# A change to a kernel

A Trainium2 kernel in raw Bass. Each change is traced through the code before it is run; then its result is given, and at the end why.

## The inputs

From the reference program:

~~~python
D_MODEL = 1024
BATCH = 1
SEQ = 2048
DEPTH = 1
DEC_BATCH = 8
DEC_SEQ = 16
PAST_LEN = 1024
CHUNK = 64
D_MIX = D_MODEL
D_A = D_MIX // 2
A_GROUPS = 4
A_GROUP_DIM = D_A // A_GROUPS
GMLP_CHUNK = 128
D_B = D_MIX - D_A
B_HEADS = 8
B_HEAD_DIM = D_B // B_HEADS
CONV_WIDTH = 4
LRU_C = 8.0
N_GROUPS = 4
EXPERTS_PER_GROUP = 8
N_EXPERTS = N_GROUPS * EXPERTS_PER_GROUP
TOP_K_INNER = 2
D_EXPERT = D_MODEL // 2
MOE_BLOCK = 128
EPS = 1e-6
kernel_name = "hymba_gmlp_rglru_hier_moe_stream_step"
~~~

The reference program's inputs, by name, type and shape:

~~~text
x_prompt: float32 [1, 2048, 1024]
x_sample: float32 [8, 16, 1024]
state_conv: float32 [1, 8, 3, 512]
state_rglru: float32 [1, 8, 512]
norm1_g: float32 [1, 1024]
w_in: float32 [1, 1024, 2048]
gmlp_ln_g: float32 [1, 512]
gmlp_ln_b: float32 [1, 512]
gmlp_w_s: float32 [1, 4, 128, 128]
gmlp_b_s: float32 [1, 4, 128]
conv_w: float32 [1, 4, 512]
conv_b: float32 [1, 512]
lru_w_a: float32 [1, 8, 64, 64]
lru_b_a: float32 [1, 8, 64]
lru_w_x: float32 [1, 8, 64, 64]
lru_b_x: float32 [1, 8, 64]
lru_lambda: float32 [1, 512]
w_out: float32 [1, 1024, 1024]
norm2_g: float32 [1, 1024]
router_group_w: float32 [1, 1024, 4]
router_group_b: float32 [1, 4]
router_expert_w: float32 [1, 1024, 32]
router_expert_b: float32 [1, 32]
expert_w_gate: float32 [1, 32, 1024, 512]
expert_w_up: float32 [1, 32, 1024, 512]
expert_w_down: float32 [1, 32, 512, 1024]
final_norm_g: float32 [1024]
~~~

## The kernel

This version passes the check below. Parts that the changes do not touch are left out, as marked.

~~~python
from contextlib import ExitStack
import concourse.bass as bass
from concourse import mybir
ALU = mybir.AluOpType
ACT = mybir.ActivationFunctionType
AX = mybir.AxisListType
F32 = mybir.dt.float32
U32 = mybir.dt.uint32
I32 = mybir.dt.int32
BF16 = mybir.dt.bfloat16
P = 128
D = 1024
KD = D // P
DA = 512
NC = DA // P
GT = 2
G = GT * P
SEQ = 2048
NPG = SEQ // G
STREAMS, FRAMES = 8, 16
NTOK = SEQ + STREAMS * FRAMES
NTILE = NTOK // P
TAPS = 4
NG, EPG = 4, 8
NE = NG * EPG
DE = 512
KE = DE // P
SIZES = (180, 156, 140, 132, 128)
CH = SIZES[0]
HF = CH // 2
CPE = -(-NTOK // CH)
SLOTS = CPE * CH
TMIN = 66
NW = NE + 1
EPS = 1e-6
GELU_C = 0.7978845608028654
BANKS = 8
BANK = 512
N_PAD = 96
RG = 4
# ... lines 41 to 51 left out
    def bank(self, seg, job):
        return self.where[seg, job][0]
    def before(self, seg, it, job):
        b, u = self.where[seg, job]
        return it * self.per[seg][b] + (self.first[seg][b] + u)
# ... lines 57 to 66 left out
PAIRS = range(KD // 2)
JOBS = PsumJobs([
# ... lines 69 to 79 left out
def squares(g, what, t):
    if what == "in":
        if isinstance(g, int) and g == 0:
            return t
        return (g - 1) * 2 * GT + GT + t
    if isinstance(g, int) and g >= NPG - 1:
        return (NPG - 1) * 2 * GT + GT + 1 + (g - NPG + 1) * GT + t
    return g * 2 * GT + 2 * GT + t
def hymba_step(nc, a):
    with ExitStack() as ctx:
        def sb(name, shape, dt=F32):
            return ctx.enter_context(nc.sbuf_tensor(name, shape, dt))
        def sem(name):
            return ctx.enter_context(nc.semaphore(name))
        acc = nc.dram_tensor("acc_rows", [NTOK, D], F32).ap()
        h2_rows = nc.dram_tensor("h2_rows", [NTOK, D], F32).ap()
        table = nc.dram_tensor("slot_table", [NE * SLOTS + CH, 2], U32).ap()
# ... lines 97 to 101 left out
        xa, xr = rows_m[:, 0], rows_m[:, 1]
# ... lines 103 to 105 left out
        h2 = catT.rearrange("p k n -> p (k n)").rearrange("p (t d) -> p t d", t=GT)
# ... lines 107 to 114 left out
        g1b = sb("g1b", [P, D])
        g2b = sb("g2b", [P, D])
# ... lines 117 to 122 left out
        rw = sb("rw", [P, KD, NG + NE])
        rb = sb("rb", [P, NG + NE])
        ident = sb("ident", [P, P])
        before = sb("before", [P, P], BF16)
# ... lines 127 to 136 left out
        mhalf = sb("mhalf", [P, NC])
        pad = sb("pad", [P, N_PAD])
        ssq = sb("ssq", [P, RG])
        rstd = sb("rstd", [P, RG])
# ... lines 141 to 177 left out
        idx_out = sb("idx_out", [HF, 2, 2], U32)
        idx_nx = sb("idx_nx", [HF, 2, 2], U32)
        idx_y = sb("idx_y", [HF, 2, 2], U32)
# ... lines 181 to 187 left out
        part = gate_m[0:HF, 0:2].rearrange("p a b c -> p (a b c)").rearrange("p (h d) -> p h d", h=2)
        yfin = gate_m[0:HF, 2:4].rearrange("p a b c -> p (a b c)").rearrange("p (h d) -> p h d", h=2)
# ... lines 190 to 198 left out
        ysb = w_out[0:HF, o:o + 2 * D].rearrange("p (h d) -> p h d", h=2)
        o += 2 * D
        junk = w_out[0:HF, o:o + D]
        tinit = aT.rearrange("p a b -> p (a b)")[:, 0:2 * CH].bitcast(U32).rearrange("p (n t) -> p n t", t=2)
        ps = [ctx.enter_context(nc.psum_tensor(f"ps{b}", [P, BANK], F32)) for b in range(BANKS)]
# ... lines 204 to 236 left out
        h2_ready = [sem(f"h2_ready{t}") for t in range(GT)]
# ... lines 238 to 251 left out
        plan_ready = sem("plan_ready")
        w_loaded = [[sem(f"w_loaded{i}{x}") for x in ("gu", "d")] for i in range(2)]
        ix_loaded = sem("ix_loaded")
        xg_loaded = sem("xg_loaded")
        sg_ready = sem("sg_ready")
        nx_loaded = sem("nx_loaded")
        io_ready = sem("io_ready")
        part_loaded = sem("part_loaded")
        part_stored = sem("part_stored")
        iy_ready = sem("iy_ready")
        ysq_ready = sem("ysq_ready")
        yms_ready = sem("yms_ready")
        yrs_ready = sem("yrs_ready")
        yfin_ready = sem("yfin_ready")
        y_stored = sem("y_stored")
        moe_carry = sem("moe_carry")
        fg_loaded = sem("fg_loaded")
        def wait(eng, s, value):
            if not (isinstance(value, int) and value <= 0):
                eng.wait_ge(s, value)
        def wait_full(eng, seg, it, job):
            eng.wait_ge(psum_full[JOBS.bank(seg, job)], JOBS.before(seg, it, job) + 1)
            return ps[JOBS.bank(seg, job)]
        def wait_free(eng, seg, it, job):
            wait(eng, psum_read[JOBS.bank(seg, job)], JOBS.before(seg, it, job))
            return ps[JOBS.bank(seg, job)]
        def wait_out(eng, seg, it, job):
            eng.wait_ge(psum_read[JOBS.bank(seg, job)], JOBS.before(seg, it, job) + 1)
        def full(seg, job):
            return psum_full[JOBS.bank(seg, job)]
        def read(seg, job):
            return psum_read[JOBS.bank(seg, job)]
        pads = iter(range(N_PAD))
        def carry(eng):
            n = next(pads)
            return eng.tensor_tensor(pad[:, n:n + 1], mhalf[:, 0:1], mhalf[:, 0:1], ALU.mult)
        N_CONST = 12
        def size_ends(eng):
            return [0] + [eng.value_load(plan[0:1, 2 * P + k:2 * P + k + 1], min_val=2 * k + 2, max_val=P - 2)
                          for k in range(len(SIZES))]
        def pair(bank, size):
            return bank[:, 0:2 * CH].rearrange("p (k n) -> p k n", n=CH)[:, :, 0:size]
        block = ctx.enter_context(nc.Block())
        @block.sync
        def _(sp):
            def load_x(g, t, dst, s):
                sp.dma_start(dst[:, t], a["x"].rearrange("(n p) d -> n p d", p=P)[bass.ds(g * GT + t, 1)]
                             .rearrange("a p d -> p (a d)")).then_inc(s[t], 16)
            for t in range(GT):
                load_x(0, t, xa, xa_loaded)
            sp.dma_start(g1b[:], a["norm1_g"].broadcast_to([P, D])).then_inc(g1_loaded, 16)
            early = [
                (cw[:], a["conv_w"]), (cb[:], a["conv_b"]), (lam[:], a["lam"]),
# ... lines 305 to 307 left out
            for dst, src in early:
                sp.dma_start(dst, src).then_inc(conv_loaded, 16)
            win = a["w_in"].rearrange("(k p) n -> p k n", p=P)
            def load_w(lo):
                sp.dma_start(w_in_v[:, :, lo:lo + DA], win[:, :, lo:lo + DA]).then_inc(w1_loaded[lo // DA], 16)
# ... lines 313 to 320 left out
            small = [
                (lngb[:], a["ln_g"].broadcast_to([P, DA])), (lnbb[:], a["ln_b"].broadcast_to([P, DA])),
                (bsb[:], a["b_s"].rearrange("a (g t) -> a g t", g=NC).broadcast_to([P, NC, P])),
                (wsT[:], a["w_sT"].rearrange("g s t -> s g t")),
                (g2b[:], a["norm2_g"].broadcast_to([P, D])),
                (rb[:], a["router_b"].broadcast_to([P, NG + NE])),
                (rw[:, :, 0:NG], a["router_gw"].rearrange("(p k) n -> p k n", p=P)),
                (rw[:, :, NG:NG + NE], a["router_ew"].rearrange("(p k) n -> p k n", p=P)),
            ]
            for dst, src in small:
                sp.dma_start(dst, src).then_inc(const_dma, 16)
            load_w(3 * DA)
            for s in range(STREAMS):
                r = slice(FRAMES * s, FRAMES * (s + 1))
# ... lines 335 to 344 left out
            for q in range(4):
                sp.dma_start(tv[q], tinit[0:NE * CPE // 4].rearrange("p n t -> p (n t)")).then_inc(table_ready, 16)
            sp.dma_start(table[NE * SLOTS:].rearrange("(a n) c -> a (n c)", a=1),
                         tinit[0:1].rearrange("p n t -> p (n t)")).then_inc(table_ready, 16)
            sp.dma_start(w_out_v, a["w_out"].rearrange("(k p) n -> p k n", p=P)).then_inc(const_w2, 16)
            def rows(dst, g, t):
                n = g * GT + t
                return dst[0:NTOK].rearrange("(n p) d -> n p d", p=P)[bass.ds(n, 1)].rearrange("a p d -> p (a d)")
            def group(seg, it, g, nxt, tiles):
                for t in range(nxt):
                    if t == 0:
                        wait_full(sp, seg, it, "xT3")
                    load_x(g + 2, t, xa, xa_loaded)
                for t in range(tiles):
                    wait_out(sp, seg, it, f"o{t}1")
                    sp.dma_start(rows(acc, g, t), xr[:, t]).then_inc(acc_stored[t], 16)
                for t in range(tiles):
                    sp.wait_ge(h2_ready[t], g + 1)
                    sp.dma_start(rows(h2_rows, g, t), h2[:, t]).then_inc(h2_stored[t], 16)
            def next_xr(seg, it, g, tiles):
                for t in range(tiles):
                    sp.wait_ge(h2_stored[t], 16 * g)
                    sp.wait_ge(acc_stored[t], 16 * g)
                    load_x(g, t, xr, xr_loaded)
# ... lines 369 to 385 left out
                sp.dma_start(a["conv_s"][:, c], xbs[:, c, :, FRAMES:FRAMES + TAPS - 1]).then_inc(state_out, 16)
            sp.wait_ge(h_ready, NPG + 1)
            sp.dma_start(a["h_s"], h0s[:]).then_inc(state_out, 16)
            wait_full(sp, "last", 0, "u1")
            def gate_up(e, i):
                for dst, src in ((wg_e[i], a["w_gate"]), (wu_e[i], a["w_up"])):
                    sp.dma_start(dst.rearrange("p k f -> p (k f)"), src.rearrange("e (p k) f -> e p (k f)", p=P)[bass.ds(e, 1)]
                                 .rearrange("a p n -> p (a n)")).then_inc(w_loaded[i][0], 16)
            def down(e, i):
                sp.dma_start(wd_e[i], a["w_down"].rearrange("e (f p) d -> e p f d", p=P)[bass.ds(e, 1)]
                             .rearrange("a p f d -> p (a f) d")).then_inc(w_loaded[i][1], 16)
            gate_up(0, 0)
            down(0, 0)
            group("last", 0, NPG, 0, 1)
            sp.wait_ge(xn_ready, GT * NPG + 1)
            sp.dma_start(g1b[:], a["final_g"].broadcast_to([P, D])).then_inc(fg_loaded, 16)
            sp.wait_ge(acc_stored[0], 16 * (NPG + 1))
            sp.wait_ge(h2_stored[0], 16 * (NPG + 1))
            wait_out(sp, "plan", 0, "plan")
            chunks = sp.value_load(plan[0:1, 2 * P + len(SIZES) - 1:2 * P + len(SIZES)], min_val=2 * len(SIZES), max_val=P - 2)
            def expert(q):
                return sp.value_load(plan[0:1, bass.ds(q, 1)], min_val=0, max_val=NE - 1)
# ... lines 408 to 410 left out
            with sp.Fori(2, chunks, 2) as q:
                for i in range(2):
                    e = expert(q + i)
                    wait_full(sp, "chunk", q + i - 2, f"gu{KE - 1}")
                    gate_up(e, i)
                    wait_full(sp, "chunk", q + i - 2, f"y{KD // 2 - 1}")
                    down(e, i)
            sp.wait_ge(state_out, 16 * (NC + 4))
# ... lines 419 to 423 left out
        def _(pool):
            def made(ins, s=const_pool):
                ins.then_inc(s, 1)
            pool.nop().then_inc(pay_free, 1)
            nc.gpsimd.memset(ident[:], 0.0).then_inc(pool_link, 1)
            nc.gpsimd.memset(before[:], 1.0).then_inc(pool_link, 1)
            nc.gpsimd.memset(mhalf[:], -0.5).then_inc(pool_link, 1)
            nc.gpsimd.memset(each[:], 1.0).then_inc(pool_link, 1)
            pool.wait_ge(pool_link, 4)
            made(nc.gpsimd.affine_select(out=ident[:], in_=ident[:], compare_op=ALU.not_equal, fill=1.0, base=0,
# ... lines 434 to 463 left out
            def scatter(n, t):
                pool.wait_ge(slot_ready, n + 1)
                carry(pool)
                for k in range(2):
                    pool.indirect_dma_start(table, bass.IndirectOffsetOnAxis(ap=slot[:, t, k:k + 1], axis=0),
                                            pay[:, t, k, :], None).then_inc(scattered, 16)
            def group(g, tiles, prev, ahead):
                for t in range(tiles):
                    pool.wait_ge(var_ready, g * GT + t + 1)
                    carry(pool)
                    nc.gpsimd.tensor_scalar(vrs[:, t], vmv[:, t, :, 1], EPS, None, ALU.add).then_inc(vrs_link, 1)
                    pool.wait_ge(vrs_link, g * GT + t + 1)
                    nc.gpsimd.tensor_tensor(vrs[:, t], vrs[:, t], mhalf[:], ALU.pow).then_inc(vrs_ready, 1)
                for t in range(ahead):
                    root(t, squares(g + 1, "in", t))
                for t in range(prev):
                    scatter((g - 1) * GT + t, t)
                for t in range(tiles):
                    root(GT + t, squares(g, "x1", t))
                if prev:
                    pool.wait_ge(scattered, 16 * 2 * GT * g)
                    pool.nop().then_inc(pay_free, 1)
# ... lines 486 to 492 left out
            pool.wait_ge(scattered, 16 * 2 * NTILE)
            def load_index_at(row, dst, s):
                pool.dma_start(dst[:], table[bass.ds(row, CH)].rearrange("(p h) c -> p h c", h=2)).then_inc(s, 16)
            def gather():
                for h in range(2):
                    pool.indirect_dma_start(xg[:, h, :], None, h2_rows,
                                            bass.IndirectOffsetOnAxis(ap=idx_in[:, h, 0:1], axis=0),
                                            bounds_check=NTOK - 1, oob_is_err=False).then_inc(xg_loaded, 16)
            load_index_at(0, idx_in, ix_loaded)
            load_index_at(0, idx_nx, nx_loaded)
# ... lines 503 to 509 left out
            chunks = pool.value_load(plan[0:1, 2 * P + len(SIZES) - 1:2 * P + len(SIZES)], min_val=2 * len(SIZES), max_val=P - 2)
            def load_index(q, dst, s):
                row = pool.value_load(plan[0:1, bass.ds(q + P, 1)], min_val=0, max_val=NE * SLOTS)
                load_index_at(row, dst, s)
            def carried(n):
                pool.wait_ge(moe_carry, n)
                carry(pool).then_inc(moe_carry, 1)
            pool.wait_ge(xg_loaded, 32)
            load_index(1, idx_in, ix_loaded)
            pool.wait_ge(ix_loaded, 32)
            wait_full(pool, "pre", 0, "xT3")
            gather()
            for h in range(2):
                pool.dma_start(idx_y[:, h, :], table[0:CH].rearrange("(p h) c -> p h c", h=2)[:, h, :]).then_inc(y_stored, 16)
            pool.nop().then_inc(yrs_ready, 1)
            pool.nop().then_inc(moe_carry, 1)
            with pool.Fori(0, chunks) as q:
                pool.wait_ge(nx_loaded, 16 * q + 16)
                carried(5 * q + 1)
                nc.gpsimd.tensor_copy(idx_out[:], idx_nx[:]).then_inc(io_ready, 1)
                pool.wait_ge(io_ready, q + 1)
                carried(5 * q + 2)
                for h in range(2):
                    pool.indirect_dma_start(part[:, h, :], None, acc,
                                            bass.IndirectOffsetOnAxis(ap=idx_out[:, h, 0:1], axis=0),
                                            bounds_check=NTOK - 1, oob_is_err=False).then_inc(part_loaded, 16)
                load_index(q + 1, idx_nx, nx_loaded)
                pool.wait_ge(xg_loaded, 32 * q + 64)
                load_index(q + 2, idx_in, ix_loaded)
                pool.wait_ge(ix_loaded, 16 * q + 48)
                wait_full(pool, "chunk", q, "xT3")
                carried(5 * q + 3)
                gather()
                for i in range(2):
                    for h in range(2):
                        wait_out(pool, "chunk", q, f"r{i}{h}")
                carried(5 * q + 4)
                for h in range(2):
                    pool.indirect_dma_start(acc, bass.IndirectOffsetOnAxis(ap=idx_out[:, h, 0:1], axis=0),
                                            ysb[:, h, :], None,
                                            bounds_check=NTOK - 1, oob_is_err=False).then_inc(part_stored, 16)
                pool.wait_ge(y_stored, 32 * q + 32)
                pool.wait_ge(ysq_ready, 2 * q + 3)
                carried(5 * q + 5)
                nc.gpsimd.tensor_copy(idx_y[:], idx_out[:]).then_inc(iy_ready, 1)
                nc.gpsimd.tensor_scalar(rstd[0:HF, 0:2], ssq[0:HF, 0:2], 1.0 / D, EPS, ALU.mult,
                                        ALU.add).then_inc(yms_ready, 1)
                pool.wait_ge(yms_ready, q + 1)
                nc.gpsimd.tensor_tensor(rstd[0:HF, 0:2], rstd[0:HF, 0:2], mhalf[0:HF, 0:2], ALU.pow).then_inc(yrs_ready, 1)
                pool.wait_ge(iy_ready, q + 1)
                pool.wait_ge(yfin_ready, 2 * q + 2)
                carried(5 * q + 6)
                for h in range(2):
                    pool.indirect_dma_start(a["y"], bass.IndirectOffsetOnAxis(ap=idx_y[:, h, 0:1], axis=0),
                                            yfin[:, h, :], None,
                                            bounds_check=NTOK - 1, oob_is_err=False).then_inc(y_stored, 16)
                pool.wait_ge(part_stored, 32 * q + 32)
            pool.wait_ge(xg_loaded, 32 * chunks + 64)
            pool.wait_ge(nx_loaded, 16 * chunks + 16)
            pool.wait_ge(y_stored, 32 * chunks + 32)
        @block.tensor
        def _(pe):
            def inputs(seg, it, tiles, have):
                n = tiles * P
                pe.wait_ge(xn_ready, have)
                for j in range(4):
                    bank = wait_free(pe, seg, it, f"xT{j}")
                    for kk in range(2):
                        for t in range(tiles):
                            mm = pe.transpose(bank[:, kk * n + t * P:kk * n + (t + 1) * P],
                                              xa[:, t, (2 * j + kk) * P:(2 * j + kk + 1) * P], ident[:])
                    mm.then_inc(full(seg, f"xT{j}"), 1)
            def group(seg, it, g, tiles, prev, ahead):
                n = tiles * P
# ... lines 584 to 591 left out
                def first_use(s, count):
                    if seg == "first":
                        pe.wait_ge(s, count)
# ... lines 595 to 660 left out
            def logits(seg, it, t):
                bank = wait_free(pe, seg, it, f"lg{t}")
                wait_out(pe, seg, it, f"h2T{t}b")
                for k in range(KD):
                    mm = pe.matmul(bank[:, 0:NG + NE], h2T[:, k, :], rw[:, k, :], start=(k == 0), stop=(k == KD - 1))
                mm.then_inc(full(seg, f"lg{t}"), 1)
            def count_places(seg, it, tiles, gp):
                bank = wait_free(pe, seg, it, "pf")
                n = tiles * NE
                pe.wait_ge(hot_ready, gp * GT + tiles)
                pe.matmul(bank[:, 0:n], before[:], picked[:, 0:tiles, :], start=True, stop=True)
                mm = pe.matmul(bank[:, n:2 * n], each[:], picked[:, 0:tiles, :], start=True, stop=True)
                mm.then_inc(full(seg, "pf"), 1)
# ... lines 674 to 704 left out
            def chunk(q, i, size):
                pe.wait_ge(w_loaded[i][0], 16 * (q - i) + 32)
                for f in range(KE):
                    bank = wait_free(pe, "chunk", q, f"gu{f}")
                    for m, w in enumerate((wg_e[i], wu_e[i])):
                        for k in range(KD):
                            mm = pe.matmul(bank[:, m * CH:m * CH + size], w[:, k, f * P:(f + 1) * P],
                                           xTm[:, k, :, 0:size // 2],
                                           start=(k == 0), stop=(k == KD - 1))
                    mm.then_inc(full("chunk", f"gu{f}"), 1)
                columns("chunk", q, q + 1, size)
                wait_out(pe, "chunk", q, f"gu{KE - 1}")
                pe.wait_ge(w_loaded[i][1], 8 * (q - i) + 16)
                for j in PAIRS:
                    bank = wait_free(pe, "chunk", q, f"y{j}")
                    for k in range(2):
                        d = (2 * j + k) * P
                        for f in range(KE):
                            mm = pe.matmul(bank[:, k * CH:k * CH + size], wd_e[i][:, f, d:d + P], hTm[:, f, 0:size],
                                           start=(f == 0), stop=(f == KE - 1))
                    mm.then_inc(full("chunk", f"y{j}"), 1)
                for i in range(2):
                    wait_out(pe, "chunk", q, f"y{1 + 2 * i}")
                    for h in range(2):
                        bank = wait_free(pe, "chunk", q, f"r{i}{h}")
                        for d in range(4):
                            at, n = h * (size // 2), max(size // 2, TMIN)
                            mm = pe.transpose(bank[0:n, d * P:(d + 1) * P], yT[:, 4 * i + d, at:at + n], ident[:])
                        mm.then_inc(full("chunk", f"r{i}{h}"), 1)
                wait_out(pe, "chunk", q, "xT3")
# ... lines 735 to 739 left out
        def _(act):
            def h2_columns(seg, it, t, gp, sq_n):
                act.wait_ge(sq_ready, sq_n)
                for i, half in enumerate("ab"):
                    bank = wait_full(act, seg, it, f"h2T{t}{half}")
                    nc.scalar.copy(h2T[:, 4 * i:4 * i + 4, :], bank[:, :].rearrange("p (k n) -> p k n", k=4))\
                        .then_inc(read(seg, f"h2T{t}{half}"), 1)
            def router_exp(t, gp):
                act.wait_ge(dv_ready, gp * GT + t + 1)
                nc.scalar.activation(dv[:, t, 0:NG + 1], dv[:, t, 0:NG + 1], ACT.Exp).then_inc(dve_exp, 1)
            def square(src, col, n):
                wait(act, sq_ready, n)
                nc.scalar.activation(h2T[:].rearrange("p a b -> p (a b)"), src, ACT.Square,
                                     accum_out=ssq[:, col:col + 1]).then_inc(sq_ready, 1)
            def input_columns(seg, it, tiles):
                n = tiles * P
                for j in range(4):
                    bank = wait_full(act, seg, it, f"xT{j}")
                    nc.scalar.copy(hT[:, 2 * j:2 * j + 2, 0:n], bank[:, 0:2 * n].rearrange("p (k n) -> p k n", k=2))\
                        .then_inc(read(seg, f"xT{j}"), 1)
            def group(seg, it, g, tiles, prev, ahead):
                n = tiles * P
                act.wait_ge(halo_ready, g + 1)
                for p in range(2):
                    if 0 < p <= prev:
                        h2_columns(seg, it, p - 1, g - 1, squares(g - 1, "x1", prev - 1) + 1)
                    bank = wait_full(act, seg, it, f"xb{p}")
                    if seg == "last":
                        for cc in range(2):
                            ins = nc.scalar.copy(xbs[:, 2 * p + cc, :, TAPS - 1:],
                                                 bank[:, cc * n:(cc + 1) * n].rearrange("p (s f) -> p s f", f=FRAMES))
                    else:
                        ins = nc.scalar.copy(xbT[:, 2 * p:2 * p + 2, TAPS - 1:],
                                             bank[:, 0:2 * n].rearrange("p (c n) -> p c n", c=2))
                    ins.then_inc(read(seg, f"xb{p}"), 1)
                if prev > 1:
                    h2_columns(seg, it, 1, g - 1, squares(g - 1, "x1", prev - 1) + 1)
                for c in range(NC):
                    bank = wait_full(act, seg, it, f"ga{c}")
                    for m in range(2):
                        ins = nc.scalar.activation(ri[:, m, c, 0:n], bank[:, m * n:(m + 1) * n], ACT.Sigmoid,
                                                   bias=nb[:, m, c:c + 1])
                    ins.then_inc(read(seg, f"ga{c}"), 1)
                for t in range(prev):
                    router_exp(t, g - 1)
                for t in range(ahead):
                    act.wait_ge(xa_loaded[t], 16 * g + 32)
                    square(xa[:, t], t, squares(g + 1, "in", t))
                if seg == "first":
                    act.wait_ge(table_ready, 16 * 5)
                    act.wait_ge(const_dve, 8)
                wait_out(act, seg, it, f"ga{NC - 1}")
                for c in range(NC):
                    nc.scalar.activation(aT[:, c, 0:n], ri[:, 0, c, 0:n], ACT.Exp, scale=nsp[:, c:c + 1])
                    nc.scalar.activation(ri[:, 0, c, 0:n], ri[:, 0, c, 0:n], ACT.Tanh, scale=nsp[:, c:c + 1])\
                        .then_inc(at_ready, 1)
                for p in range(2):
                    bank = wait_full(act, seg, it, f"gg{p}")
                    v = bank[:, 0:2 * n].rearrange("p (c n) -> p c n", c=2)
                    nc.scalar.copy(gS[:, 2 * p:2 * p + 2, 0:n], v)
                    nc.scalar.activation(gt[:, 2 * p:2 * p + 2, 0:n], v, ACT.Square)\
                        .then_inc(read(seg, f"gg{p}"), 1)
                act.wait_ge(gin_ready, g + 1)
                nc.scalar.activation(gt[:, :, 0:n], gt[:, :, 0:n], ACT.Tanh, scale=GELU_C).then_inc(gth_ready, 1)
                act.wait_ge(q_ready, g + 1)
                nc.scalar.activation(qT[:, :, 0:n], qT[:, :, 0:n], ACT.Sqrt, scale=-1.0).then_inc(gain_ready, 1)
                if ahead:
                    input_columns(seg, it, ahead)
                for t in range(tiles):
                    wait_out(act, seg, it, f"o{t}1")
                    square(xr[:, t], GT + t, squares(g, "x1", t))
# ... lines 811 to 829 left out
            def x_columns(seg, q, size):
                for j in PAIRS:
                    bank = wait_full(act, seg, q, f"xT{j}")
                    both = bank[:, 0:2 * CH].rearrange("p (x n) -> p x n", n=HF)[:, :, 0:size // 2]
                    nc.scalar.copy(xTm[:, 2 * j:2 * j + 2].rearrange("p k h n -> p (k h) n")[:, :, 0:size // 2], both)\
                        .then_inc(read(seg, f"xT{j}"), 1)
            def chunk(q, size):
                for f in range(KE):
                    bank = wait_full(act, "chunk", q, f"gu{f}")
                    nc.scalar.activation(sg[:, f, 0:size], bank[:, 0:size], ACT.Silu).then_inc(sg_ready, 1)
                x_columns("chunk", q, size)
                for h in range(2):
                    for i in range(2):
                        wait_out(act, "chunk", q, f"r{i}{h}")
                    act.wait_ge(ysq_ready, 2 * q + 1 + h)
                    act.wait_ge(yrs_ready, q + 1)
                    nc.scalar.activation(junk[0:size // 2], ysb[0:size // 2, h], ACT.Square,
                                         accum_out=ssq[0:size // 2, h:h + 1]).then_inc(ysq_ready, 1)
            act.nop().then_inc(ysq_ready, 1)
            x_columns("pre", 0, CH)
            wait_out(act, "plan", 0, "plan")
            ends = size_ends(act)
            for k, size in enumerate(SIZES):
                with act.Fori(ends[k], ends[k + 1]) as q:
                    chunk(q, size)
        @block.vector
        def _(dve):
            V = nc.vector
            def linked(s):
                state = [0, 0]
                def start(base):
                    state[0], state[1] = base, 0
                def link(ins):
                    state[1] += 1
                    ins.then_inc(s, 1)
                    dve.wait_ge(s, state[0] + state[1])
                return start, link, state
# ... lines 867 to 870 left out
            def input_rows(g, tiles):
                for t in range(tiles):
                    dve.wait_ge(rs_ready, squares(g, "in", t) + 1)
                    V.scalar_tensor_tensor(out=xa[:, t], in0=xa[:, t], scalar=rstd[:, t:t + 1], in1=g1b[:],
                                           op0=ALU.mult, op1=ALU.mult).then_inc(xn_ready, 1)
# ... lines 876 to 885 left out
            dve.wait_ge(conv_loaded, 16 * 6)
            dve.wait_ge(act_link, 4)
            V.tensor_tensor(lamt[:, 0], lamt[:, 0], lamt[:, 2], ALU.add).then_inc(const_dve, 1)
            dve.wait_ge(const_dve, 7)
            V.tensor_scalar(nsp[:], lamt[:, 0], -8.0, None, ALU.mult).then_inc(const_dve, 1)
            MAIN, CHOOSE, ASSIGN = 22, 13, 9
            def by_k(x, spread):
                return x.rearrange("p (m k) -> p k m", k=KD) if spread else x.rearrange("p (k m) -> p k m", k=KD)
            def group(seg, it, g, tiles, prev, ahead):
                n = tiles * P
                start_m(g * MAIN)
                for c in range(NC):
                    if c % 2 == 0:
                        wait_out(dve, seg, it, f"xb{c // 2}")
# ... lines 900 to 918 left out
                for t in range(tiles):
# ... lines 920 to 928 left out
                    for c in range(NC):
                        ins = V.tensor_scalar(vn[:, t, c * P:(c + 1) * P], bank[:, c * P:(c + 1) * P],
                                              vmv[:, t, c, 0:1], vrs[:, t, c:c + 1], ALU.subtract, ALU.mult)
                    ins.then_inc(read(seg, f"v{t}"), 1)
                    if t == 0 and prev > 1:
                        choose(seg, it, 1, g - 1)
# ... lines 935 to 987 left out
                for p in range(2):
                    bank = wait_full(dve, seg, it, f"u{p}")
                    V.tensor_tensor(catT[:, 2 * p:2 * p + 2, 0:n], bank[:, 0:2 * n].rearrange("p (c n) -> p c n", c=2),
                                    sS[:, 2 * p:2 * p + 2, 0:n], ALU.mult).then_inc(read(seg, f"u{p}"), 1)
                if prev:
                    assign(seg, it, prev, g - 1)
                for t in range(tiles):
                    dve.wait_ge(xr_loaded[t], 16 * g + 16)
                    for h in range(2):
                        bank = wait_full(dve, seg, it, f"o{t}{h}")
                        x = xr[:, t, h * BANK:(h + 1) * BANK]
                        V.tensor_tensor(x, bank[:, :], x, ALU.add).then_inc(read(seg, f"o{t}{h}"), 1)
                for t in range(tiles):
                    dve.wait_ge(rs_ready, squares(g, "x1", t) + 1)
                    V.scalar_tensor_tensor(out=by_k(h2[:, t], 0), in0=by_k(xr[:, t], 1), scalar=rstd[:, GT + t:GT + t + 1],
                                           in1=by_k(g2b[:], 1), op0=ALU.mult, op1=ALU.mult).then_inc(h2_ready[t], 1)
                if seg == "first":
                    assert main[1] == MAIN, main[1]
            def choose(seg, it, t, gp):
                start_c((gp * GT + t) * CHOOSE)
                bank = wait_full(dve, seg, it, f"lg{t}")
                V.tensor_tensor(gl[:, t, 0:NG], bank[:, 0:NG], rb[:, 0:NG], ALU.add)
                V.tensor_tensor(el[:, t], bank[:, NG:NG + NE], rb[:, NG:], ALU.add).then_inc(read(seg, f"lg{t}"), 1)
                wait_out(dve, seg, it, f"lg{t}")
                carry(dve)
                clink(V.max(m8[:, t, 0], gl[:, t]))
                carry(dve)
                clink(V.max_index(i8[:, t, 0], m8[:, t, 0], gl[:, t]))
                clink(V.tensor_copy(rf[:, t, 0:1], i8[:, t, 0, 0:1]))
                clink(V.tensor_scalar(mk[:, t], iota32[:, 0:NG], rf[:, t, 0:1], None, ALU.is_equal))
                clink(V.tensor_scalar(ein[:, t], el[:, t, 0:EPG], mk[:, t, 0:1], None, ALU.mult))
                for j in range(1, NG):
                    clink(V.scalar_tensor_tensor(out=ein[:, t], in0=el[:, t, j * EPG:(j + 1) * EPG],
                                                 scalar=mk[:, t, j:j + 1], in1=ein[:, t], op0=ALU.mult, op1=ALU.add))
                carry(dve)
                clink(V.max(m8[:, t, 1], ein[:, t]))
                carry(dve)
                clink(V.max_index(i8[:, t, 1], m8[:, t, 1], ein[:, t]))
                V.tensor_scalar(rf[:, t, 3:4], rf[:, t, 0:1], float(EPG), None, ALU.mult)
                clink(V.tensor_copy(rf[:, t, 1:3], i8[:, t, 1, 0:2]))
                clink(V.tensor_scalar(rf[:, t, 1:3], rf[:, t, 1:3], rf[:, t, 3:4], None, ALU.add))
                V.tensor_scalar(hot[:, t, 0], iota32[:, 0:NE], rf[:, t, 1:2], None, ALU.is_equal)
                clink(V.tensor_scalar(hot[:, t, 1], iota32[:, 0:NE], rf[:, t, 2:3], None, ALU.is_equal))
                V.tensor_tensor(picked[:, t], hot[:, t, 0], hot[:, t, 1], ALU.add).then_inc(hot_ready, 1)
                V.tensor_scalar(dv[:, t, 0:NG], gl[:, t, 0:NG], m8[:, t, 0, 0:1], None, ALU.subtract)
                V.tensor_tensor(dv[:, t, NG:NG + 1], m8[:, t, 1, 1:2], m8[:, t, 1, 0:1], ALU.subtract).then_inc(dv_ready, 1)
                assert choose_n[1] == CHOOSE, choose_n[1]
            def take_places(seg, it, tiles):
                bank = wait_full(dve, seg, it, "pf")
                V.tensor_copy(places[:, 0:64 * tiles], bank[:, 0:64 * tiles]).then_inc(read(seg, "pf"), 1)
            def assign(seg, it, tiles, gp):
                bank = places
# ... lines 1040 to 1119 left out
            V.tensor_scalar(diag[:, 0], ident[:], pq[:, 0:1], None, ALU.mult)
            V.tensor_scalar(diag[:, 1], ident[:], pq[:, 1:2], None, ALU.mult).then_inc(diag_ready, 1)
            bank = wait_full(dve, "plan", 0, "plan")
            V.tensor_copy(plan[0:1, 2 * P:2 * P + len(SIZES)], pairs[0:1]).then_inc(plan_ready, 1)
            dve.wait_ge(plan_ready, 1)
            V.tensor_copy(plan[0:1, 0:2 * P], bank[0:1, 0:2 * P]).then_inc(read("plan", "plan"), 1)
            wait_out(dve, "plan", 0, "plan")
            ends = size_ends(dve)
            def chunk(q, size):
                for f in range(KE):
                    bank = ps[JOBS.bank("chunk", f"gu{f}")]
                    dve.wait_ge(sg_ready, KE * q + f + 1)
                    V.tensor_tensor(hTm[:, f, 0:size], bank[:, CH:CH + size], sg[:, f, 0:size], ALU.mult)\
                        .then_inc(read("chunk", f"gu{f}"), 1)
                for j in PAIRS:
                    bank = wait_full(dve, "chunk", q, f"y{j}")
                    V.tensor_copy(yT[:, 2 * j:2 * j + 2, 0:size], pair(bank, size)).then_inc(read("chunk", f"y{j}"), 1)
                dve.wait_ge(io_ready, q + 1)
                dve.wait_ge(part_loaded, 32 * q + 32)
                for i in range(2):
                    for h in range(2):
                        bank = wait_full(dve, "chunk", q, f"r{i}{h}")
                        V.scalar_tensor_tensor(out=ysb[0:size // 2, h, i * BANK:(i + 1) * BANK], in0=bank[0:size // 2, :],
                                                     scalar=idx_out[0:size // 2, h, 1:2].bitcast(F32),
                                                     in1=part[0:size // 2, h, i * BANK:(i + 1) * BANK], op0=ALU.mult, op1=ALU.add)\
                            .then_inc(read("chunk", f"r{i}{h}"), 1)
                dve.wait_ge(yrs_ready, q + 2)
                dve.wait_ge(y_stored, 32 * q + 32)
                for h in range(2):
                    V.scalar_tensor_tensor(out=yfin[0:size // 2, h], in0=ysb[0:size // 2, h], scalar=rstd[0:size // 2, h:h + 1],
                                           in1=g1b[0:size // 2], op0=ALU.mult, op1=ALU.mult).then_inc(yfin_ready, 1)
            dve.wait_ge(fg_loaded, 16)
            for k, size in enumerate(SIZES):
                with dve.Fori(ends[k], ends[k + 1]) as q:
                    chunk(q, size)
def kernel(**inputs):
    import numpy as np
    import concourse.bacc as bacc
    from concourse.bass_utils import run_bass_kernel_spmd
    x = {n: np.ascontiguousarray(v) for n, v in inputs.items()}
    cols = lambda v: np.ascontiguousarray(v.reshape(-1, NC, P).transpose(2, 1, 0))
    arrays = {
        "x": np.concatenate([x["x_prompt"].reshape(SEQ, D), x["x_sample"].reshape(-1, D)]),
        "conv_state": cols(x["state_conv"][0].reshape(-1, DA)).reshape(P, NC, STREAMS, TAPS - 1),
        "h0": cols(x["state_rglru"][0]),
        "norm1_g": x["norm1_g"], "w_in": x["w_in"][0], "ln_g": x["gmlp_ln_g"], "ln_b": x["gmlp_ln_b"],
        "w_sT": np.ascontiguousarray(x["gmlp_w_s"][0].transpose(0, 2, 1)),
        "b_s": x["gmlp_b_s"][0].reshape(1, NC * P),
        "conv_w": cols(x["conv_w"][0]), "conv_b": cols(x["conv_b"])[:, :, 0].copy(),
        "lru_w": np.stack([x["lru_w_a"][0], x["lru_w_x"][0]]),
        "gate_b": np.stack([cols(x[n].reshape(1, DA))[:, :, 0] for n in ("lru_b_a", "lru_b_x")], axis=1),
        "lam": cols(x["lru_lambda"])[:, :, 0].copy(),
        "w_out": x["w_out"][0], "norm2_g": x["norm2_g"],
        "router_gw": x["router_group_w"][0], "router_ew": x["router_expert_w"][0],
        "router_b": np.concatenate([x["router_group_b"], x["router_expert_b"]], axis=1),
        "w_gate": x["expert_w_gate"][0], "w_up": x["expert_w_up"][0], "w_down": x["expert_w_down"][0],
        "final_g": x["final_norm_g"].reshape(1, D),
    }
    outs = {"y": (NTOK, D), "conv_p": (P, NC, TAPS - 1), "h_p": (P, NC), "v_s": (STREAMS * FRAMES, DA),
            "conv_s": (P, NC, STREAMS, TAPS - 1), "h_s": (P, NC, STREAMS)}
    nc = bacc.Bacc("TRN2", target_bir_lowering=False, num_devices=1)
    aps = {n: nc.dram_tensor(f"in_{n}", v.shape, F32, kind="ExternalInput").ap() for n, v in arrays.items()}
    aps |= {n: nc.dram_tensor(f"out_{n}", v, F32, kind="ExternalOutput").ap() for n, v in outs.items()}
    hymba_step(nc, aps)
    r = run_bass_kernel_spmd(nc, [{f"in_{n}": v for n, v in arrays.items()}], core_ids=[0]).results[0]
    y = r["out_y"]
    rows = lambda v: np.moveaxis(v, (1, 0), (-2, -1)).reshape(*v.shape[2:], DA)
    return (y[:SEQ].reshape(1, SEQ, D), y[SEQ:].reshape(STREAMS, FRAMES, D),
            rows(r["out_conv_p"]).reshape(1, 1, TAPS - 1, DA), rows(r["out_h_p"]).reshape(1, 1, DA),
            r["out_v_s"].reshape(1, STREAMS, FRAMES, DA), rows(r["out_conv_s"]).reshape(1, STREAMS, TAPS - 1, DA),
            rows(r["out_h_s"]).reshape(1, STREAMS, DA))
~~~

## The check

Each version is built for the chip and then run in the instruction-level simulator with its race detector on. The run must end, and the outputs must be finite and agree with the reference within bounds. A version can fail by a data race, a semaphore race, a deadlock, NaN or inf, wrong values, a read of memory that it has not written, or a refusal by the build. The simulator fills memory that was never written with NaN and refuses most reads of bytes that still belong to an earlier tile.

## Change 1, to the kernel above

~~~diff
--- before.py
+++ after.py
@@ -255,9 +255,11 @@
         xg_loaded = sem("xg_loaded")
         sg_ready = sem("sg_ready")
         nx_loaded = sem("nx_loaded")
+        none_loaded = sem("none_loaded")
         io_ready = sem("io_ready")
         part_loaded = sem("part_loaded")
         part_stored = sem("part_stored")
+        added = sem("added")
         iy_ready = sem("iy_ready")
         ysq_ready = sem("ysq_ready")
         yms_ready = sem("yms_ready")
@@ -324,8 +326,8 @@
                 (wsT[:], a["w_sT"].rearrange("g s t -> s g t")),
                 (g2b[:], a["norm2_g"].broadcast_to([P, D])),
                 (rb[:], a["router_b"].broadcast_to([P, NG + NE])),
-                (rw[:, :, 0:NG], a["router_gw"].rearrange("(p k) n -> p k n", p=P)),
-                (rw[:, :, NG:NG + NE], a["router_ew"].rearrange("(p k) n -> p k n", p=P)),
+                (rw[:, :, 0:NG], a["router_gw"].rearrange("(k p) n -> p k n", p=P)),
+                (rw[:, :, NG:NG + NE], a["router_ew"].rearrange("(k p) n -> p k n", p=P)),
             ]
             for dst, src in small:
                 sp.dma_start(dst, src).then_inc(const_dma, 16)
@@ -389,8 +391,8 @@
             wait_full(sp, "last", 0, "u1")
             def gate_up(e, i):
                 for dst, src in ((wg_e[i], a["w_gate"]), (wu_e[i], a["w_up"])):
-                    sp.dma_start(dst.rearrange("p k f -> p (k f)"), src.rearrange("e (p k) f -> e p (k f)", p=P)[bass.ds(e, 1)]
-                                 .rearrange("a p n -> p (a n)")).then_inc(w_loaded[i][0], 16)
+                    sp.dma_start(dst, src.rearrange("e (k p) f -> e p k f", p=P)[bass.ds(e, 1)]
+                                 .rearrange("a p k f -> p (a k) f")).then_inc(w_loaded[i][0], 16)
             def down(e, i):
                 sp.dma_start(wd_e[i], a["w_down"].rearrange("e (f p) d -> e p f d", p=P)[bass.ds(e, 1)]
                              .rearrange("a p f d -> p (a f) d")).then_inc(w_loaded[i][1], 16)
@@ -521,52 +523,64 @@
             gather()
             for h in range(2):
                 pool.dma_start(idx_y[:, h, :], table[0:CH].rearrange("(p h) c -> p h c", h=2)[:, h, :]).then_inc(y_stored, 16)
+            load_index_at(NE * SLOTS, idx_out, none_loaded)
             pool.nop().then_inc(yrs_ready, 1)
             pool.nop().then_inc(moe_carry, 1)
-            with pool.Fori(0, chunks) as q:
-                pool.wait_ge(nx_loaded, 16 * q + 16)
-                carried(5 * q + 1)
-                nc.gpsimd.tensor_copy(idx_out[:], idx_nx[:]).then_inc(io_ready, 1)
-                pool.wait_ge(io_ready, q + 1)
-                carried(5 * q + 2)
+            def fetch_rows():
                 for h in range(2):
                     pool.indirect_dma_start(part[:, h, :], None, acc,
                                             bass.IndirectOffsetOnAxis(ap=idx_out[:, h, 0:1], axis=0),
                                             bounds_check=NTOK - 1, oob_is_err=False).then_inc(part_loaded, 16)
+            def roots(n):
+                pool.wait_ge(y_stored, 32 * n + 32)
+                pool.wait_ge(ysq_ready, 2 * n + 3)
+                carried(6 * n + 2)
+                nc.gpsimd.tensor_copy(idx_y[:], idx_out[:]).then_inc(iy_ready, 1)
+                nc.gpsimd.tensor_scalar(rstd[0:HF, 0:2], ssq[0:HF, 0:2], 1.0 / D, EPS, ALU.mult,
+                                        ALU.add).then_inc(yms_ready, 1)
+                pool.wait_ge(yms_ready, n + 1)
+                nc.gpsimd.tensor_tensor(rstd[0:HF, 0:2], rstd[0:HF, 0:2], mhalf[0:HF, 0:2], ALU.pow).then_inc(yrs_ready, 1)
+            def store_rows(n, c):
+                pool.wait_ge(yfin_ready, 2 * n + 2)
+                carried(c)
+                for h in range(2):
+                    pool.indirect_dma_start(a["y"], bass.IndirectOffsetOnAxis(ap=idx_y[:, h, 0:1], axis=0),
+                                            yfin[:, h, :], None,
+                                            bounds_check=NTOK - 1, oob_is_err=False).then_inc(y_stored, 16)
+            pool.wait_ge(none_loaded, 16)
+            fetch_rows()
+            with pool.Fori(0, chunks) as q:
+                pool.wait_ge(added, 2 * q + 2)
+                carried(6 * q + 1)
+                for h in range(2):
+                    pool.indirect_dma_start(acc, bass.IndirectOffsetOnAxis(ap=idx_out[:, h, 0:1], axis=0),
+                                            ysb[:, h, :], None,
+                                            bounds_check=NTOK - 1, oob_is_err=False).then_inc(part_stored, 16)
+                roots(q)
+                pool.wait_ge(nx_loaded, 16 * q + 16)
+                pool.wait_ge(iy_ready, q + 1)
+                pool.wait_ge(part_stored, 32 * q + 32)
+                carried(6 * q + 3)
+                nc.gpsimd.tensor_copy(idx_out[:], idx_nx[:]).then_inc(io_ready, 1)
+                pool.wait_ge(io_ready, q + 1)
+                carried(6 * q + 4)
+                fetch_rows()
                 load_index(q + 1, idx_nx, nx_loaded)
+                store_rows(q, 6 * q + 5)
                 pool.wait_ge(xg_loaded, 32 * q + 64)
                 load_index(q + 2, idx_in, ix_loaded)
                 pool.wait_ge(ix_loaded, 16 * q + 48)
                 wait_full(pool, "chunk", q, "xT3")
-                carried(5 * q + 3)
+                carried(6 * q + 6)
                 gather()
-                for i in range(2):
-                    for h in range(2):
-                        wait_out(pool, "chunk", q, f"r{i}{h}")
-                carried(5 * q + 4)
-                for h in range(2):
-                    pool.indirect_dma_start(acc, bass.IndirectOffsetOnAxis(ap=idx_out[:, h, 0:1], axis=0),
-                                            ysb[:, h, :], None,
-                                            bounds_check=NTOK - 1, oob_is_err=False).then_inc(part_stored, 16)
-                pool.wait_ge(y_stored, 32 * q + 32)
-                pool.wait_ge(ysq_ready, 2 * q + 3)
-                carried(5 * q + 5)
-                nc.gpsimd.tensor_copy(idx_y[:], idx_out[:]).then_inc(iy_ready, 1)
-                nc.gpsimd.tensor_scalar(rstd[0:HF, 0:2], ssq[0:HF, 0:2], 1.0 / D, EPS, ALU.mult,
-                                        ALU.add).then_inc(yms_ready, 1)
-                pool.wait_ge(yms_ready, q + 1)
-                nc.gpsimd.tensor_tensor(rstd[0:HF, 0:2], rstd[0:HF, 0:2], mhalf[0:HF, 0:2], ALU.pow).then_inc(yrs_ready, 1)
-                pool.wait_ge(iy_ready, q + 1)
-                pool.wait_ge(yfin_ready, 2 * q + 2)
-                carried(5 * q + 6)
-                for h in range(2):
-                    pool.indirect_dma_start(a["y"], bass.IndirectOffsetOnAxis(ap=idx_y[:, h, 0:1], axis=0),
-                                            yfin[:, h, :], None,
-                                            bounds_check=NTOK - 1, oob_is_err=False).then_inc(y_stored, 16)
-                pool.wait_ge(part_stored, 32 * q + 32)
+            carried(6 * chunks + 1)
+            roots(chunks)
+            pool.wait_ge(iy_ready, chunks + 1)
+            store_rows(chunks, 6 * chunks + 3)
             pool.wait_ge(xg_loaded, 32 * chunks + 64)
             pool.wait_ge(nx_loaded, 16 * chunks + 16)
-            pool.wait_ge(y_stored, 32 * chunks + 32)
+            pool.wait_ge(part_stored, 32 * chunks)
+            pool.wait_ge(y_stored, 32 * chunks + 64)
         @block.tensor
         def _(pe):
             def inputs(seg, it, tiles, have):
@@ -833,18 +847,25 @@
                     both = bank[:, 0:2 * CH].rearrange("p (x n) -> p x n", n=HF)[:, :, 0:size // 2]
                     nc.scalar.copy(xTm[:, 2 * j:2 * j + 2].rearrange("p k h n -> p (k h) n")[:, :, 0:size // 2], both)\
                         .then_inc(read(seg, f"xT{j}"), 1)
+            def row_squares(n):
+                for h in range(2):
+                    act.wait_ge(added, 2 * n + 1 + h)
+                    act.wait_ge(ysq_ready, 2 * n + 1 + h)
+                    act.wait_ge(yrs_ready, n + 1)
+                    nc.scalar.activation(junk, ysb[:, h], ACT.Square, accum_out=ssq[0:HF, h:h + 1]).then_inc(ysq_ready, 1)
             def chunk(q, size):
                 for f in range(KE):
                     bank = wait_full(act, "chunk", q, f"gu{f}")
                     nc.scalar.activation(sg[:, f, 0:size], bank[:, 0:size], ACT.Silu).then_inc(sg_ready, 1)
+                    if f == 1:
+                        row_squares(q)
                 x_columns("chunk", q, size)
-                for h in range(2):
-                    for i in range(2):
-                        wait_out(act, "chunk", q, f"r{i}{h}")
-                    act.wait_ge(ysq_ready, 2 * q + 1 + h)
-                    act.wait_ge(yrs_ready, q + 1)
-                    nc.scalar.activation(junk[0:size // 2], ysb[0:size // 2, h], ACT.Square,
-                                         accum_out=ssq[0:size // 2, h:h + 1]).then_inc(ysq_ready, 1)
+                act.wait_ge(part_stored, 32 * q + 32)
+                act.wait_ge(yfin_ready, 2 * q + 2)
+                for i in range(2):
+                    bank = wait_full(act, "chunk", q, f"r{i}0")
+                    nc.scalar.copy(ysb[0:size // 2, 0, i * BANK:(i + 1) * BANK], bank[0:size // 2, :])\
+                        .then_inc(read("chunk", f"r{i}0"), 1)
             act.nop().then_inc(ysq_ready, 1)
             x_columns("pre", 0, CH)
             wait_out(act, "plan", 0, "plan")
@@ -852,6 +873,7 @@
             for k, size in enumerate(SIZES):
                 with act.Fori(ends[k], ends[k + 1]) as q:
                     chunk(q, size)
+            row_squares(ends[-1])
         @block.vector
         def _(dve):
             V = nc.vector
@@ -889,8 +911,6 @@
             dve.wait_ge(const_dve, 7)
             V.tensor_scalar(nsp[:], lamt[:, 0], -8.0, None, ALU.mult).then_inc(const_dve, 1)
             MAIN, CHOOSE, ASSIGN = 22, 13, 9
-            def by_k(x, spread):
-                return x.rearrange("p (m k) -> p k m", k=KD) if spread else x.rearrange("p (k m) -> p k m", k=KD)
             def group(seg, it, g, tiles, prev, ahead):
                 n = tiles * P
                 start_m(g * MAIN)
@@ -999,8 +1019,8 @@
                         V.tensor_tensor(x, bank[:, :], x, ALU.add).then_inc(read(seg, f"o{t}{h}"), 1)
                 for t in range(tiles):
                     dve.wait_ge(rs_ready, squares(g, "x1", t) + 1)
-                    V.scalar_tensor_tensor(out=by_k(h2[:, t], 0), in0=by_k(xr[:, t], 1), scalar=rstd[:, GT + t:GT + t + 1],
-                                           in1=by_k(g2b[:], 1), op0=ALU.mult, op1=ALU.mult).then_inc(h2_ready[t], 1)
+                    V.scalar_tensor_tensor(out=h2[:, t], in0=xr[:, t], scalar=rstd[:, GT + t:GT + t + 1], in1=g2b[:],
+                                           op0=ALU.mult, op1=ALU.mult).then_inc(h2_ready[t], 1)
                 if seg == "first":
                     assert main[1] == MAIN, main[1]
             def choose(seg, it, t, gp):
@@ -1125,33 +1145,44 @@
             V.tensor_copy(plan[0:1, 0:2 * P], bank[0:1, 0:2 * P]).then_inc(read("plan", "plan"), 1)
             wait_out(dve, "plan", 0, "plan")
             ends = size_ends(dve)
+            def add_rows(n):
+                dve.wait_ge(part_loaded, 32 * n + 32)
+                for h in range(2):
+                    for i in range(2):
+                        wait(dve, read("chunk", f"r{i}{h}"), JOBS.before("chunk", n, f"xT{2 * i + h}"))
+                    V.scalar_tensor_tensor(out=ysb[:, h], in0=ysb[:, h], scalar=idx_out[:, h, 1:2].bitcast(F32),
+                                           in1=part[:, h], op0=ALU.mult, op1=ALU.add).then_inc(added, 1)
+            def norm_rows(n):
+                dve.wait_ge(yrs_ready, n + 2)
+                dve.wait_ge(y_stored, 32 * n + 32)
+                for h in range(2):
+                    V.scalar_tensor_tensor(out=yfin[:, h], in0=ysb[:, h], scalar=rstd[0:HF, h:h + 1],
+                                           in1=g1b[0:HF], op0=ALU.mult, op1=ALU.mult).then_inc(yfin_ready, 1)
             def chunk(q, size):
                 for f in range(KE):
                     bank = ps[JOBS.bank("chunk", f"gu{f}")]
                     dve.wait_ge(sg_ready, KE * q + f + 1)
                     V.tensor_tensor(hTm[:, f, 0:size], bank[:, CH:CH + size], sg[:, f, 0:size], ALU.mult)\
                         .then_inc(read("chunk", f"gu{f}"), 1)
+                    if f == 0:
+                        add_rows(q)
+                    if f == 2:
+                        norm_rows(q)
                 for j in PAIRS:
                     bank = wait_full(dve, "chunk", q, f"y{j}")
                     V.tensor_copy(yT[:, 2 * j:2 * j + 2, 0:size], pair(bank, size)).then_inc(read("chunk", f"y{j}"), 1)
-                dve.wait_ge(io_ready, q + 1)
-                dve.wait_ge(part_loaded, 32 * q + 32)
+                dve.wait_ge(part_stored, 32 * q + 32)
+                dve.wait_ge(ysq_ready, 2 * q + 3)
                 for i in range(2):
-                    for h in range(2):
-                        bank = wait_full(dve, "chunk", q, f"r{i}{h}")
-                        V.scalar_tensor_tensor(out=ysb[0:size // 2, h, i * BANK:(i + 1) * BANK], in0=bank[0:size // 2, :],
-                                                     scalar=idx_out[0:size // 2, h, 1:2].bitcast(F32),
-                                                     in1=part[0:size // 2, h, i * BANK:(i + 1) * BANK], op0=ALU.mult, op1=ALU.add)\
-                            .then_inc(read("chunk", f"r{i}{h}"), 1)
-                dve.wait_ge(yrs_ready, q + 2)
-                dve.wait_ge(y_stored, 32 * q + 32)
-                for h in range(2):
-                    V.scalar_tensor_tensor(out=yfin[0:size // 2, h], in0=ysb[0:size // 2, h], scalar=rstd[0:size // 2, h:h + 1],
-                                           in1=g1b[0:size // 2], op0=ALU.mult, op1=ALU.mult).then_inc(yfin_ready, 1)
+                    bank = wait_full(dve, "chunk", q, f"r{i}1")
+                    V.tensor_copy(ysb[0:size // 2, 1, i * BANK:(i + 1) * BANK], bank[0:size // 2, :])\
+                        .then_inc(read("chunk", f"r{i}1"), 1)
             dve.wait_ge(fg_loaded, 16)
             for k, size in enumerate(SIZES):
                 with dve.Fori(ends[k], ends[k + 1]) as q:
                     chunk(q, size)
+            add_rows(ends[-1])
+            norm_rows(ends[-1])
 def kernel(**inputs):
     import numpy as np
     import concourse.bacc as bacc
~~~

### Trace

1. Hunks in order.
 - (a) New semaphores `none_loaded` and `added`.
 - (b) The router loads into `rw` change from `(p k)` to `(k p)`.
 - (c) `gate_up` loads `wg_e`/`wu_e` as `(k p)`, three-dimensional on both sides.
 - (d) The Pool loop is rotated. `idx_out` is first loaded from `table[NE*SLOTS:]` and `part` fetched with it. Trip q finishes chunk q-1, and a tail finishes the last one. `carried` counts go from 5 to 6 per trip.
 - (e) ACT gets `row_squares` after `f == 1`, copies of `r{i}0` into `ysb[:, 0]`, and a tail.
 - (f) DVE loses `by_k` and writes `h2` straight.
 - (g) DVE gets `add_rows` after f=0, `norm_rows` after f=2, copies of `r{i}1` into `ysb[:, 1]`, and a tail.

2. Feature order, (b), (c), (f). Before, `by_k` put feature m*8+k at column k*128+m, which matches `(p k)` weights. Now column k*128+p holds feature k*128+p, which matches `(k p)`. `logits` contracts `h2T[:, k]` with `rw[:, k]`, and `gu` contracts `xTm[:, k]` with `w[:, k]`. The bodies of `columns` and of the h2 transposes are left out, but both sides of the permutation change together. In `gate_up`, `p (a k) f` has shape [128, 8, 512], equal to `wg_e[i]`, whose old `rearrange("p k f -> ...")` shows three dimensions. Each load still adds 16. The order is consistent.

3. Is `idx_out` written before use? `load_index_at(NE * SLOTS, idx_out, none_loaded)` reads exactly the last CH rows, which SP filled from `tinit`. `pool.wait_ge(none_loaded, 16)` precedes `fetch_rows()`. DVE reads `idx_out` only after `part_loaded` reaches 32, hence after that load. The fill value in `tinit` is on a left-out line. The old code multiplied padding rows by the same weights.

4. What do `add_rows(0)` and `row_squares(0)` read? `ysb` is a slice of `w_out`, which SP loads under `const_w2`; now it is read before any chunk wrote it. DVE is past `sg_ready >= 1`, which follows ACT reading gu0, which follows PE's gu0, queued after PE's `w_out` products. The Trainium skill's TensorE page says matmuls complete in program order, so overwriting `w_out` there is safe. Whether the weights cover every byte of the slice depends on left-out offset lines. `part` is a slice of `gate_m`; the old chunk 0 (size 180, all 90 partitions) read any padding rows there that the gather had skipped. The dummy result goes nowhere, since its row numbers are the table's empty rows and the scatters drop out-of-range rows.

5. Pool carry counts. The nop gives 1. Trip 0 calls carried with 1, 2, 3, 4, 5, 6, leaving 7 = 6*1+1 for trip 1. With chunks = 40 the loop ends at 241; the tail waits 241, 242, 243. Each wait is the exact value. Traced calls of `carry` there rise from 6 to 9; `N_PAD` is 96, and some callers are left out, so the total cannot be formed.

6. Trip q=0 over the three engines. DVE: gu0 multiply, then `add_rows(0)` with `part_loaded >= 32` from the pre-loop fetch; `added` becomes 2. ACT: silu 0 and 1, then squares with `added >= 1, 2`, `ysq_ready >= 1, 2` and `yrs_ready >= 1` (nop); `ysq_ready` becomes 3. Pool: `added >= 2`, scatters, then `roots(0)` with `y_stored >= 32` (the two `idx_y` loads) and `ysq_ready >= 3`; `yrs_ready` becomes 2. DVE at f=2: `yrs_ready >= 2`, `y_stored >= 32`; `yfin_ready` becomes 2. Pool: `part_stored >= 32`, copies `idx_nx`, fetches, then `store_rows(0)` with `yfin_ready >= 2`. Each wait's source comes earlier than the wait in its own queue.

7. Can a cycle form through PE? DVE's f=2 needs silu 2, which ACT issues after `row_squares`; that needs only `added`, given after f=0. Pool's late `gather` needs xT3 of chunk q; PE's `columns` for q needs rows gathered in trip q-1 (or before the loop). PE's y jobs need gu3 read, which follows `norm_rows`, which needs Pool's `roots(q)`; `roots` needs no y job. ACT's copies of `r{i}0` need `part_stored` and `yfin_ready` of the same trip, both already given. No cycle appears.

8. The new DVE wait is `wait(dve, read("chunk", f"r{i}{h}"), JOBS.before("chunk", n, f"xT{2 * i + h}"))`. It means "the r job of chunk n-1 is read" if r{i}{h} and xT{2i+h} share a bank and xT is the bank's first job in the chunk. Could it demand a gu job not yet read? That would be a hang at f=0. The `assign` and job lines are left out. The index 2i+h runs 0, 1, 2, 3 in the r order, which agrees with four banks used by xT then by r, and gu with y on the other four; then per = 2 and the wait is 2n+first. No printed line contradicts that. This stays an unverified dependence.

9. Overwrites of `ysb`. ACT writes half 0 after `part_stored >= 32q+32` (scatter has read) and `yfin_ready >= 2q+2` (norm has read). DVE writes half 1 after the same `part_stored` and `ysq_ready >= 2q+3` (ACT's squares of both halves done); its own norm read is earlier than its gu3 read, which PE's y jobs wait for, and the write waits for PE's r jobs, which come after those. The next `add_rows` waits on the read counts of r00, r10 (ACT) and r01, r11 (DVE), so it also orders DVE after its own copies. The Trainium skill's VectorE page warns that same-engine read-after-write needs a semaphore, and this is that semaphore. Norm reads the sum through the chain added, squares, roots, `yrs_ready`.

10. The other buffers.
 - `idx_out`: the copy follows `added` (DVE read), `part_stored` (scatter offsets) and `iy_ready` (idx_y copy).
 - `part`: refetched after `added`.
 - `idx_y`: `y_stored >= 32n+32` covers the previous store.
 - `yfin`: the same wait in `norm_rows`.
 - `ssq`: `yrs_ready >= n+1`.
 - `rstd`: overwritten only after squares of n+1, which follow `added` n+1, later than norm n on DVE.
 - `junk`: the second square waits the first's count.
 - `sg`: PE's next gu waits for DVE's read of that bank, so the removed ACT waits on r are not needed for it.

11. Does the accumulation stay exact? Trip q scatters chunk q-1 to `acc`, waits `part_stored`, then gathers for chunk q. A token in two experts therefore reads the earlier sum, and its second `y` store follows the first by `y_stored`. For size 128, ysb rows 64..89 are stale but finite, their slots are empty, and stores skip them.

12. Tail with chunks = 40. `part_loaded >= 1312` = 32 from the first fetch plus 40*32. `added` 81, 82; `ysq_ready >= 83`; `yrs_ready >= 42`; `yfin_ready >= 82`; the final `y_stored` is 32 + 41*32 = 1344 = 32*40+64. `part_stored` is 1280. All sums are met exactly, and `ends[-1]` and `chunks` read the same plan cell.

13. Legality. The new ACT and DVE PSUM copies read one bank and write fp32 SBUF at partition 0. `add_rows` has two SBUF tensors and a scalar all starting in quadrant 0. Pool touches no PSUM.

14. Weighing: no certain fault is found. The riskiest new access is the in-place read of `ysb` by `add_rows`, closed across trips by the r/xT wait of step 8 and on trip 0 by the `w_out` load. The remaining doubt is the hidden bank assignment and slice offsets. The forecast is a pass.

Verdict before the run: it passes the check (chance of passing: 81 in 100).

### Result

The version passed the check. It also gave the right result on a Trainium2 chip.

## Why change 1 passed

A near version deadlocked:

~~~text
DeadlockException: Deadlock detected!
simulate(): machine quiescent with 8 timeline(s) still parked — deadlock:
  Core 0: PL waits for an instruction of its own.
  The program has branches, so an instruction said to be still to come may never run.
  Core 0: PL is stuck at I-763 (TensorTensor, kernel.py:289): moe_carry (Sem190) is 193 and must be >= 194. PL I-763 (TensorTensor, kernel.py:289) would add 1, but PL is stuck at it; 1 more instruction would add to it.
[cut]
~~~

From that version to this one:

~~~diff
--- before.py
+++ after.py
@@ -574,4 +574,5 @@
                 carried(6 * q + 6)
                 gather()
+            carried(6 * chunks + 1)
             roots(chunks)
             pool.wait_ge(iy_ready, chunks + 1)
~~~

The place that could most easily break is the Pool's own count on `moe_carry`. `carried(n)` waits for n and then adds 1, so no argument may exceed the adds already made, and here each one equals them. The nop gives 1. A trip makes six calls, `6 * q + 1` to `6 * q + 6`, so the loop leaves 6 * chunks + 1. `roots(n)` always calls `carried(6 * n + 2)`, because inside the loop the scatter's `carried(6 * q + 1)` comes before it. The tail has no scatter, and `carried(6 * chunks + 1)` supplies that missing add.

The near version lacks only that line. Its message shows `moe_carry` at 193 with 194 needed. 193 is 6 * 32 + 1, so chunks was likely 32 and the stuck call is `carried(6 * n + 2)` in `roots(chunks)`. The one further adder is the call in `store_rows(chunks, 6 * chunks + 3)`, which stands behind it on Pool.

The deciding rule comes from code and message: a wait cannot be met by an add that its own engine issues at or after it. The kernel before the change had slack, with six adds per trip against a stride of 5; the new counts have none.

The trace in hindsight. Step 5 decided it: it recounts the tail's three calls against the exact value left by the loop, which is the count the near version misses by one. One step was loose without changing the outcome: step 7 says that `row_squares` "needs only `added`", but it also waits on `ysq_ready` and `yrs_ready`, which ACT's own earlier adds and Pool's nop or previous trip have already met. Its chunks = 40 was an example; the message implies 32, giving 193, 194, 195. Steps 4, 7, 8 and 11 rested on left-out lines: slice offsets, `columns`, bank assignment, the plan of chunk sizes. The pass settles, for the simulator run, that `ysb` held written data at `add_rows(0)` and that the r/xT waits neither hang nor race. The separate chip run gave the right result.

To carry over. When a loop that counts its own semaphore is rotated and its last part moved to a tail, recount the adds left by the loop against the first wait in the tail, including calls that stood only in the loop body.
